# A change to a kernel

A Trainium2 kernel in raw Bass. Each change is traced through the code before it is run; then its result is given, and at the end why.

## The inputs

From the reference program:

~~~python
D_MODEL = 1024
BATCH = 1
SEQ = 256
DEPTH = 1
N_META = 16
GRID_W = 64
DN_HEADS = 4
DN_HEAD_DIM = 128
DN_WIDTH = DN_HEADS * DN_HEAD_DIM
DN_CHUNK = 64
CONV_W = 5
AT_Q_HEADS = 8
AT_KV_HEADS = 2
AT_HEAD_DIM = 64
AT_WIDTH = AT_Q_HEADS * AT_HEAD_DIM
AT_KV_WIDTH = AT_KV_HEADS * AT_HEAD_DIM
Q_BLOCK = 128
ROPE_THETA = 10000.0
ROPE_AXIS_DIM = AT_HEAD_DIM // 2
D_FF = 4 * D_MODEL
EPS = 1e-6
MIX_WIDTH = DN_WIDTH + AT_WIDTH
IN_SIZES = (DN_WIDTH, DN_WIDTH, DN_WIDTH, DN_WIDTH, 2 * DN_HEADS, 2 * DN_HEADS, AT_WIDTH, AT_KV_WIDTH, AT_KV_WIDTH)
IN_COLS = 4 * DN_WIDTH + 4 * DN_HEADS + AT_WIDTH + 2 * AT_KV_WIDTH
DEPTH_2 = 2
N_A_LAYERS = max(1, DEPTH_2 // 2)
N_B_LAYERS = DEPTH_2 - N_A_LAYERS
A_HEADS = D_MODEL // 128
A_HEAD_DIM = 64
A_V_DIM = 2 * A_HEAD_DIM
A_QK_WIDTH = A_HEADS * 2 * A_HEAD_DIM
A_V_WIDTH = A_HEADS * A_V_DIM
LAMBDA_INIT_BASE = 0.8
LAMBDA_INIT_AMP = 0.6
LAMBDA_INIT_RATE = 0.3
ROPE_THETA_2 = 500000.0
ROT_DIM = A_HEAD_DIM // 4
def setup_inputs(seed=0):
    out = dict(first_inputs(seed))
    for name, value in second_inputs(seed + 1).items():
        if name != "x":
            out[name + "_2"] = value
    return out
def setup_inputs(seed=0):
    import zlib
    import numpy as np
    out = dict(_drawn_inputs(seed))
    spreads = {}
    factors = {'dn_out_norm': 2.982,
     'q_norm': 8.0,
     'k_norm': 8.0,
     'norm_mix_post': 3.178,
     'norm_mlp_pre': 3.674,
     'norm_mlp_post': 3.456,
     'a_lambda_q2_2': 8.0,
     'a_lambda_k2_2': 8.0,
     'a_subln_g_2': 4.716,
     'kv_norm_g_2': 5.83,
     'mix_pre_g_2': 3.784,
     'mix_post_g_2': 3.576,
     'ffn_pre_g_2': 3.168,
     'ffn_post_g_2': 4.707,
     'a_lambda_q1_2': 64.0,
     'a_lambda_k1_2': 8.0}
    for name, (base, spread) in spreads.items():
        noise = np.random.default_rng([zlib.crc32(name.encode()), seed]).standard_normal(out[name].shape)
        drawn = base * np.exp(spread * noise) if base else spread * noise
        out[name] = __import__('jax').numpy.asarray(drawn.astype(out[name].dtype))
    for name, factor in factors.items():
        out[name] = (out[name] * factor).astype(out[name].dtype)
    return out
~~~

## The kernel

This version passes the check below. Parts that the changes do not touch are left out, as marked.

~~~python
from contextlib import ExitStack
import numpy as np
import concourse.bass as bass
from concourse import mybir
F32 = mybir.dt.float32
F32R = mybir.dt.float32r
ALU = mybir.AluOpType
ACT = mybir.ActivationFunctionType
AXX = mybir.AxisListType.X
ADD, SUB, MUL, MAX, POW = ALU.add, ALU.subtract, ALU.mult, ALU.max, ALU.pow
D = 1024
NEG = -1e30
EPS = 1e-6
NRAW, NHL, AHEAD = 3, 4, 3
CONST_COLS = dict(ident=128, ones=128, inclf=128, inclb=128, strf=128, strb=128, lm=896,
                  negz=384, negd=256, cos=64, sin=64, cos2=16, sin2=16)
COL_PARTS = ["norm_mix_pre", "norm_mlp_pre", "mix_pre0", "mix_pre1", "kv_norm", "ffn_pre0", "ffn_pre1"]
A_ORDER = [(0, 0), (0, 1), (1, 0), (1, 1), (0, 2), (2, 0), (2, 1), (1, 2), (3, 0), (3, 1), (2, 2), (3, 2)]
ROW_PARTS = dict(a_log=8, dt_bias=8, dn_out_norm=128, q_norm=64, k_norm=64, subln=128,
                 lq1=64, lq2=64, lk1=64, lk2=64)
def constants():
    j = np.arange(128)[:, None]
    i = np.arange(128)[None, :]
    f = lambda m: m.astype(np.float32)
    lm = [f((j // (2 * s) == i // (2 * s)) & (j // s != i // s)) for s in (1, 2, 4, 8, 16, 32, 64)]
    zero = np.zeros((128, 128), np.float32)
    strict = np.where(i > j, 0.0, NEG).astype(np.float32)
    causal = np.where(i <= j, 0.0, NEG).astype(np.float32)
    n = np.arange(256)
    fr = np.float32(10000.0) ** (-np.arange(16, dtype=np.float32) / np.float32(16))
    ang = np.concatenate([(n // 64).astype(np.float32)[:, None] * fr,
                          (n % 64).astype(np.float32)[:, None] * fr], axis=1)
    fr2 = np.float32(500000.0) ** (-np.arange(0, 16, 2, dtype=np.float32) / np.float32(16))
    ang2 = n.astype(np.float32)[:, None] * fr2
    tiles = lambda a: np.concatenate([a[:128], a[128:]], axis=1).astype(np.float32)
    parts = dict(ident=np.eye(128, dtype=np.float32), ones=zero + 1, inclf=f(i >= j), inclb=f(i <= j),
                 strf=f(i > j), strb=f(i < j), lm=np.concatenate(lm, 1),
                 negz=np.concatenate([strict, zero, strict], 1), negd=np.concatenate([zero, causal], 1),
# ... lines 39 to 45 stand in the diff
    def put(self, fn, waits, inc=True):
        self.items.append((fn, waits, (self.sem, 1) if inc else None))
        if inc:
            self.n += 1
            return (self.sem, self.n)
        return None
    def run(self, eng):
        seen = {}
        for fn, waits, inc in self.items:
            for sem, v in waits:
                if seen.get(sem.name, 0) < v:
                    eng.wait_ge(sem, v)
                    seen[sem.name] = v
            if fn is not None:
                ins = fn(eng)
                if inc is not None:
                    ins.then_inc(*inc)
def flat(ws):
    out = []
    for w in ws:
        if w is None:
# ... lines 67 to 69 left out
        else:
            out.append(w)
    return out
def program(nc, A, out):
    with ExitStack() as ctx:
        def sb(name, shape, dt=F32):
            return ctx.enter_context(nc.sbuf_tensor(name, shape, dt))
        def semaphore(name):
            return ctx.enter_context(nc.semaphore(name))
        PE, AC, DV, PO, SP = (Queue(semaphore(s)) for s in ("s_pe", "s_act", "s_dve", "s_pool", "s_sp"))
        ENG = (PE, AC, DV, PO)
        dma_n = {}
        def dma(o, i, sem, *w):
            dma_n[sem.name] = dma_n.get(sem.name, 0) + 16
            SP.items.append((lambda e: e.dma_start(o, i), flat(w), (sem, 16)))
# ... lines 85 to 93 left out
        def ts(q, o, a, s1, s2, op0, op1, *w):
            if op1 is None:
                return q.put(lambda e: e.tensor_scalar(o, a, s1, None, op0), flat(w))
            return q.put(lambda e: e.tensor_scalar(o, a, s1, s2, op0, op1), flat(w))
        def stt(o, a, s, b, op0, op1, *w):
            return DV.put(lambda e: e.scalar_tensor_tensor(o, a, s, b, op0, op1), flat(w))
# ... lines 100 to 109 left out
        PS = ctx.enter_context(nc.psum_tensor("PS", [128, 8, 512], F32))
        pf = [None] * 8
        CST = sb("CST", [128, sum(CONST_COLS.values())])
        COLS = sb("COLS", [128, 56 + 60])
        ROWS = sb("ROWS", [128, sum(ROW_PARTS.values())])
        H = sb("H", [128, 2, D])
        RAW = sb("RAW", [128, NRAW, 2048])
        WH = sb("WH", [128, NHL, 1024], F32R)
        WL = sb("WL", [128, NHL, 1024], F32R)
        UH = sb("UH", [128, 8, 272], F32R)
        UL = sb("UL", [128, 8, 272], F32R)
        MH = sb("MH", [128, 8, 256], F32R)
        ML = sb("ML", [128, 8, 256], F32R)
        WROW = sb("WROW", [128, D])
# ... lines 124 to 127 left out
        def small(n):
            sm_at[0] += n
            assert sm_at[0] <= 512
            return SM[:, sm_at[0] - n:sm_at[0]]
        at = [0]
        def scr(n, shape=None):
            at[0] += n
            assert at[0] <= NSCR, at[0]
            v = SCR[:, at[0] - n:at[0]]
            if shape is None:
                return v
            if len(shape) == 2:
                return v.rearrange("p (a b) -> p a b", a=shape[0])
            return v.rearrange("p (a b c) -> p a b c", a=shape[0], b=shape[1])
# ... lines 142 to 146 left out
        WCOL = {k: COLS[:, 8 * i:8 * i + 8] for i, k in enumerate(COL_PARTS)}
# ... lines 148 to 154 left out
        def bc(x, n, axis, p=128):
            v = x.unsqueeze(axis)
            shape = list(v.shape)
            shape[axis] = n
            return v.broadcast_to(shape)
# ... lines 160 to 162 left out
        t_x = [dma(H[:, c, :], x_tiles[:, c, :], s_h[c]) for c in range(2)]
        at[0] = 0
        XN, JK = scr(2 * D, (2, D)), scr(D)
# ... lines 166 to 178 left out
        def w_cols(w, c0, n, k=8):
            src = w.rearrange("(k p) c -> p k c", p=128)[:, :, c0:c0 + n]
            raws.append((src, k, n, "c"))
        def w_rows(w, k0, nk, c0, n):
            src = w.rearrange("(k p) c -> p k c", p=128)[:, k0:k0 + nk, c0:c0 + n]
            raws.append((src, nk, n, "r"))
# ... lines 185 to 223 left out
        halves = []
        for i, (src, a, b, kind) in enumerate(raws):
            if a * b < 2048:
                halves.append((i, None, a, b))
            elif kind == "c":
                halves += [(i, j, a, b // 2) for j in range(2)]
            else:
                halves += [(i, j, a // 2, b) for j in range(2)]
        raw_loaded, raw_read, hl_free = {}, {}, {}
        split_tok = {}
        at_half = [0, 0]
        pool_share = [2]
        def load_raw(i):
            if i < len(raws) and i not in raw_loaded:
                src, a, b, _ = raws[i]
                raw_loaded[i] = dma(raw_view(i % NRAW, a, b), src, s_raw[i % NRAW],
                                    raw_read.get(i - NRAW))
        def half_view(t, n):
            _, _, a, b = halves[n]
            return t[:, n % NHL, 0:a * b].rearrange("p (a b) -> p a b", a=a)
        def split(n):
            i, j, a, b = halves[n]
            src = raw_view(i % NRAW, raws[i][1], raws[i][2])
            if j is not None:
                src = src[:, :, b * j:b * j + b] if raws[i][3] == "c" else src[:, a * j:a * j + a, :]
            hi, lo = half_view(WH, n), half_view(WL, n)
            t = act(hi, src, ACT.Copy, raw_loaded[i], hl_free.get(n - NHL))
            q = PO if pool_share[0] and n % pool_share[0] == 0 else DV
            t = tt(q, lo, src, hi.bitcast(F32), SUB, t, hl_free.get(n - NHL))
            split_tok[n] = t
            raw_read.setdefault(i, []).append(t)
# ... lines 255 to 262 left out
        def half(held=0):
            n = at_half[1]
            while at_half[0] < min(n - held + AHEAD + 1, len(halves)):
                split(at_half[0])
                at_half[0] += 1
            at_half[1] += 1
            return n, half_view(WH, n), half_view(WL, n), split_tok[n]
# ... lines 270 to 273 left out
        def rstd(rs, ss, inv, *w):
            t = ts(PO, rs, ss, inv, EPS, MUL, ADD, *w, t_nh)
            return tt(PO, rs, rs, NH[0:rs.shape[0]].broadcast_to(list(rs.shape)), POW, t)
        def split_out(hi, lo, src, scale, *w):
            th = act(hi, src, ACT.Copy, *w, scale=scale)
            tl = stt(lo, src, scale, hi.bitcast(F32), MUL, SUB, th)
            return tl
        SSQ = small(24).rearrange("p (c n) -> p c n", c=3)
        t_junk = [None]
        def square_sum(acc, src, junk, *w):
            t_junk[0] = act(junk, src, ACT.Square, *w, t_junk[0], acc=acc)
            return t_junk[0]
        def root(o, s0, s1, t):
            t = ts(DV, o, s0, s1, D * EPS, ADD, ADD, t)
            return tt(PO, o, o, NH[0:o.shape[0]], POW, t, t_nh)
        SQD = float(D) ** 0.5
        cut = [slice(0, 512), slice(512, 1024)]
        def scale_rows(c, t_h, h=None, xn=None, p=128):
            h = H[:, c, :] if h is None else h
            xn = XN[:, c, :] if xn is None else xn
            q = SSQ[0:p, c, :]
            tq = [square_sum(q[:, 3 + i:4 + i], h[:, cut[i]], JK[0:p, cut[i]], t_h[i]) for i in range(2)]
            t = root(q[:, 5:6], q[:, 3:4], q[:, 4:5], tq)
            return [ts(DV, xn[:, cut[i]], h[:, cut[i]], q[:, 5:6], SQD, MUL, MUL, t, t_h) for i in range(2)]
        def features(tx, dests, t_free, meta=None):
            ready = []
            for k in range(8):
                b = 4 + k % 4
                for c in range(2):
                    t = tr(PS[:, b, 16 + 128 * c:144 + 128 * c], XN[:, c, 128 * k:128 * k + 128], idn,
                           pf[b], tx[c][k // 4], t_id, inc=(c == 1))
                lo_c = 16
                if meta is not None:
                    t = tr(PS[:, b, 0:16], XM[0:16, 128 * k:128 * k + 128], idn[0:16, 0:16], meta[k // 4], inc=True)
                    lo_c = 0
                for hi, lo, w in dests:
                    o0 = lo_c if hi.shape[2] == 272 else 0
                    t = split_out(hi[:, k, o0:], lo[:, k, o0:], PS[:, b, lo_c:272], w[:, k:k + 1], t, t_free, t_cols)
                pf[b] = t
# ... lines 313 to 334 stand in the diff
            yield
        def tile_features(c, dests, t_free, got, t_u):
            for k in range(8):
                b = 4 + k % 4
                t = tr(PS[:, b, 0:128], XN[:, c, 128 * k:128 * k + 128], idn, pf[b], got["x", c][k // 4], inc=True)
                for i, (hi, lo, w) in enumerate(dests):
                    o0 = hi.shape[2] - 256 + 128 * c
                    t = split_out(hi[:, k, o0:o0 + 128], lo[:, k, o0:o0 + 128], PS[:, b, 0:128], w[:, k:k + 1], t, t_free,
                                  t_cols)
# ... lines 344 to 378 stand in the diff
            toks = [[None, None], [None, None]]
            def part(i, c, piece, ms=(0, 1)):
                n, wh, wl, tw = piece
                k = ks[i]
                ah = acth[:, k, off + 128 * c:off + 128 * c + 128]
                al = actl[:, k, off + 128 * c:off + 128 * c + 128]
                first, fin = start and i == 0, i == len(ks) - 1
                for m in ms:
                    b = 2 * c + m
                    t = mm3(PS[:, b, :], ah, al, wh[:, 0, 512 * m:512 * m + 512], wl[:, 0, 512 * m:512 * m + 512],
                            first, stop and fin, tw, t_in[i], pf[b] if first else None, inc=(m == 1 or fin))
                    toks[c][m] = t
                if c == 1 and m == 1:
                    hl_free[n] = t
            for i in range(len(ks) - tail):
                while t_in[i] is None:
                    yield
                piece = half()
                part(i, 0, piece)
                part(i, 1, piece)
                yield
            while any(t is None for t in t_in):
                yield
            last = [(len(ks) - tail + i, half(i)) for i in range(tail)]
            for c in range(2):
                for m in range(2):
                    for i, piece in last:
                        part(i, c, piece, (m,))
            yield toks
        def run(gen):
            r = None
# ... lines 410 to 416 stand in the diff
            tf, free_f = {}, {}
            slot = lambda x, g: x[:, 2 * (g % 4):2 * (g % 4) + 2, :].rearrange("p a b -> p (a b)")
            def function(f1, f2, up, gate, t, old):
                if relu2:
                    t1 = act(f1, up, ACT.Relu, t, old)
                    return [tt(DV, f2, f1, up, MUL, t1, old)]
                t1 = act(f1, gate, ACT.Silu, t, old)
                return [t1, tt(DV, f2, f1, up, MUL, t1, t, old)]
# ... lines 425 to 431 stand in the diff
                pb = PS[:, c, :]
                t_f.append(function(FB[:, c, 0, 0:w], FB[:, c, 1, 0:w], pb if relu2 else pb[:, 256:512], pb[:, 0:256],
                                    tb[c], None))
                pf[c] = t_f[c]
            def first_turned():
                for g in range(lag):
                    b = 2 + g
                    for c in range(2):
                        for j in range(2):
                            t = tr(PS[:, b, 256 * j + 128 * c:256 * j + 128 * c + 128],
                                   FB[:, c, 1, 256 * g + 128 * j:256 * g + 128 * j + 128], idn, t_f[c], pf[b],
                                   inc=(c == 1 and j == 1))
                    tf[g] = pf[b] = halves_out(g, PS[:, b, :], t)
                tf[-1] = tf[-2] = tf[lag - 1]
            for g in range(lag, n + lag):
                if g < n:
                    bank = [4 + (g * nb + i) % 4 for i in range(nb)]
                    tp = []
                    for i in range(nb):
                        b = bank[i]
                        for m in range(2):
                            nn, wh, wl, tw = half()
                            for k in range(8):
                                t = mm3(PS[:, b, 256 * m:256 * m + 256], wh[:, k, :], wl[:, k, :],
                                        UH[:, k, 16:272], UL[:, k, 16:272], k == 0, k == 7,
                                        tw, t_u[k], pf[b], inc=(k == 7))
# ... lines 458 to 460 left out
                        tp.append(t)
# ... lines 462 to 466 left out
                toks = run(rows_out(MH, ML, 0, [2 * (p % 4), 2 * (p % 4) + 1], [tf[p]] * 2, p == 0, p == n - 1,
                                    tail=2 if p == n - 1 else 0))
                free_f[p] = toks
            return toks
        tx = [scale_rows(c, [t_x[c]] * 2) for c in range(2)]
        tm = scale_rows(2, [t_xm] * 2, HM[0:16, :], XM[0:16, :], 16)
        t_u = features(tx, [(UH, UL, WCOL["norm_mix_pre"])], None, meta=tm)
        start_first = everything()
        at[0] = 0
        ZS = WROW[:].rearrange("p (c n) -> p c n", c=2)
        CV = scr(12 * 272, (12, 272))
        KTOK, VTOK = scr(1024, (2, 4, 128)), scr(1024, (2, 4, 128))
        S = [scr(512, (4, 128)) for _ in range(2)]
        PAD = [SCR[:, at[0] + 276 * i:at[0] + 276 * i + 276] for i in range(3)]
        O = [scr(512, (4, 128)) for _ in range(2)]
        QS = scr(1024, (2, 8, 64))
        KVS = scr(3 * 256, (3, 256))
        grp = {(d, c): [scr(512, (4, 128)) for _ in range(5)] for c in range(2) for d in (0, 1)}
        base_gqa = at[0]
        KMT, VMT = scr(512, (4, 128)), scr(512, (4, 128))
        MT0, MDD, MM, MMT, MXT = [scr(128, (8, 16))[0:16] for _ in range(5)]
# ... lines 488 to 493 left out
        def turns(*gens):
            gens = list(gens)
            while gens:
                for g in list(gens):
                    try:
                        next(g)
                    except StopIteration:
                        gens.remove(g)
        def steps(n, gen):
            for i, _ in enumerate(gen):
# ... lines 504 to 509 left out
        n, wh, wl, tw = half()
        for k in range(8):
            t = mm3(PS[0:16, 0, 0:272], wh[:, k, :], wl[:, k, :], UH[:, k, :], UL[:, k, :], k == 0, k == 7,
                    tw, t_u[k], pf[0], inc=(k == 7))
# ... lines 514 to 521 left out
        def gates():
            for c, (t0, tn) in enumerate(tok_tile):
# ... lines 524 to 527 left out
            tb = act(BETA[:], BA[:, :, 0:8], ACT.Exp, t_ba, scale=-1.0)
            ta = tt(DV, G[:], BA[:, :, 8:16], bc(R["dt_bias"], 3, 1), ADD, t_ba, t_c)
            t = act(G2[:], G[:], ACT.Abs, ta)
            t = act(G2[:], G2[:], ACT.Exp, t, scale=-1.0)
            t = act(G2[:], G2[:], ACT.Ln, t, bias=ONEC)
            t = stt(G[:], G[:], 0.0, G2[:], MAX, ADD, t)
            t_g = stt(G[:], G[:], -1.0, bc(EAL, 3, 1), MUL, MUL, t, t_eal)
            tb = ts(DV, BETA[:], BETA[:], 1.0, None, ADD, None, tb)
            gate["beta"] = recip(BETA[:], BETA[:], tb)
# ... lines 537 to 539 left out
            for i, (d, c) in enumerate(grp):
# ... lines 541 to 543 left out
            for i, l in enumerate((incl[0], incl[1], past[0], past[1], C["ones"])):
# ... lines 545 to 555 left out
            for i, (d, c) in enumerate(grp):
# ... lines 557 to 565 left out
        for i in range(3):
            memset(DV, PAD[i][:, 0:2], 0.0, start_first)
            padz.append(memset(DV, PAD[i][:, 274:276], 0.0, start_first))
        cvt = [None] * 12
        pad_free = []
        def convs(blocks, hold=0):
# ... lines 572 to 575 left out
            for b in blocks:
                i = len(pad_free)
                n, wh, wl, tw = half()
                bank = 4 + i % 2
                for k in range(8):
                    t = mm3(PS[:, bank, 0:272], wh[:, k, :], wl[:, k, :], UH[:, k, :], UL[:, k, :], k == 0, k == 7,
                            tw, t_u[k], pf[bank], inc=(k == 7))
# ... lines 583 to 589 left out
                for j in range(1, 5):
                    t = stt(CV[:, b, :], pad[:, j:j + 272], CONVW[:, b, j:j + 1], CV[:, b, :], MUL, ADD, t)
                pad_free.append(t)
                late.append((b, t))
# ... lines 594 to 596 left out
            while late:
                silu()
            yield
        def token_rows(banks, ks, n_, dst, func, extra, u=None):
            tb = [None, None]
            uh, ul, off, tu = u or (UH, UL, 16, t_u)
            kk = 0
            for hh in range(8 // ks):
                n, wh, wl, tw = half()
                for k in range(ks):
                    for c in range(2):
                        tb[c] = mm3(PS[:, banks[c], 0:n_], uh[:, kk, off + 128 * c:off + 128 * c + 128],
                                    ul[:, kk, off + 128 * c:off + 128 * c + 128], wh[:, k, :], wl[:, k, :],
                                    kk == 0, kk == 7, tw, tu[kk], pf[banks[c]], inc=(k == ks - 1))
                    kk += 1
                hl_free[n] = tb[1]
                yield
            to = []
            for c in range(2):
                t = act(dst[c], PS[:, banks[c], 0:n_], func, tb[c], extra)
                pf[banks[c]] = t
                to.append(t)
# ... lines 619 to 621 left out
        def project_z():
            while not sqa_read:
                yield
            for r in token_rows((4, 5), 2, 512, [ZS[:, c, :] for c in range(2)], ACT.Silu, sqa_read):
                if r is not None:
                    t_z.extend(tt(PO, ZW[:, c], ZW[:, c], bc(R["dn_out_norm"], 4, 1), MUL, r[c], t_c) for c in range(2))
                yield
        def project_q():
            for r in token_rows((4, 5), 2, 512, [QS[:, c, :, :].rearrange("p a b -> p (a b)") for c in range(2)],
                                ACT.Copy, start_first):
                if r is not None:
                    t_q.extend(r)
                yield
        def project_kv():
# ... lines 636 to 638 left out
            pieces = [half(), half(1)]
            for c, (t0, tn) in enumerate(tok_tile):
                for hh, (n, wh, wl, tw) in enumerate(pieces):
                    for k in range(4):
                        kk = 4 * hh + k
                        tk[c] = mm3(where[c], UH[:, kk, t0:t0 + tn], UL[:, kk, t0:t0 + tn], wh[:, k, :], wl[:, k, :],
                                    kk == 0, kk == 7, tw, t_u[kk], pf[4], pf[5], inc=(k == 3))
                yield
            for n, _, _, _ in pieces:
                hl_free[n] = tk[2]
            for c, (t0, tn) in enumerate(tok_tile):
                t_kv.append(act(KVS[0:tn, c, :], where[c], ACT.Copy, tk, t_kv0, start_first))
# ... lines 651 to 663 left out
        def k_tokens():
            while cvt[7] is None:
                yield
            tr_ = []
            for c in range(3):
# ... lines 669 to 675 left out
                t = red(SSK[0:tn, c, 0:4], sq, ADD, t, t_s0)
                tr_.append(ts(DV, SSK[0:tn, c, 0:4], SSK[0:tn, c, 0:4], EPS, None, ADD, None, t))
# ... lines 678 to 682 left out
            t_nk.append(tt(PO, NK, SSK[:, :, 0:4], bc(bc(PH, 3, 1)[:, :, 0], 4, 2), POW, tr_, t_nh))
            yield
        def v_tokens():
            while cvt[11] is None:
# ... lines 687 to 694 left out
        def inverse(gh, M, MT, T0, XT, b, nl, p, t, nx):
            X = M
# ... lines 697 to 703 left out
            ta = tt(PO, X, every(idn), T0, SUB, t0, t1)
            yield
            t0 = tt(DV, XT, MT, every(LM[0]), MUL, tm, nx)
            tb = tt(DV, XT, every(idn), XT, SUB, t0)
            yield
            for l in range(1, nl):
                for h in range(gh):
                    t = mm(v[:, h, :], MT[:, h, :], X[:, h, :], True, True, tm, ta, pf[b], inc=(h == gh - 1))
                ty = tt(DV, T0, v, every(LM[l]), MUL, t, ta)
                pf[b] = ty
                yield
                for h in range(gh):
                    t = mm(v[:, h, :], XT[:, h, :], T0[:, h, :], True, True, ty, tb, pf[b], inc=(h == gh - 1))
                ta = tt(DV, X, X, v, SUB, t)
                pf[b] = ta
                yield
                if l < nl - 1:
                    for h in range(gh):
                        t = tr(v[:, h, :], X[:, h, :], idn[0:p, 0:p], ta, pf[b], inc=(h == gh - 1))
                    tb = act(XT, v, ACT.Copy, t)
                    pf[b] = tb
                    yield
            yield ta
        t_inv, t_m = {}, {}
        def weights(dst, d, c, v, t):
            b = [BETA[:, c, 4 * d + h:4 * d + h + 1] for h in range(4)]
            if d == 0:
                for h in range(4):
                    t = stt(dst[:, h, :], v[:, h, :], b[h], grp[d, c][1][:, h, :], MUL, MUL, t, t_bk, t_decay[d, c],
# ... lines 733 to 737 left out
        def groups_start(c, b):
            while not t_bk:
# ... lines 740 to 748 left out
        def group(d, c, b):
            T0, QK, X, MT, XT = grp[d, c]
            while (d, c) not in t_m:
# ... lines 752 to 754 left out
            for r in inverse(4, X, MT, T0, XT, b, 7, 128, t_m[d, c], [start_first, t_decay[d, c], t_m[d, c], t_nk]):
                if r is not None:
# ... lines 757 to 760 left out
        def q_products():
            while cvt[3] is None:
                yield
            SQ = QTT
            tq = tt(PO, SQ, CV[:, 0:4, 16:272], CV[:, 0:4, 16:272], MUL, cvt[0:4], tS[0], tS[1])
# ... lines 766 to 774 left out
            for c in range(2):
                for j in range(4):
                    t = mm(PS[:, 6, 4 * c + j:4 * c + j + 1], SQ[:, j, 128 * c:128 * c + 128], C["ones"][:, 0:1],
                           True, True, tq, t_c, pf[6], inc=True)
            t = pf[6] = ts(DV, SSK[:, 0:2, 4:8], PS[:, 6, 0:8].rearrange("p (c n) -> p c n", c=2), EPS, None, ADD, None,
# ... lines 780 to 782 left out
            t_rq.append(tt(DV, RQ2, RK[:, 0:2, 4:8], RK[:, 0:2, 4:8], MUL, t))
            yield
        tS, tO, t_o = {}, {}, []
        def meta_chunk(b0, b1):
            while not t_bk:
# ... lines 788 to 796 left out
            for r in inverse(8, MM, MMT, MT0, MXT, b0, 4, 16, t, [start_first, t_decay[2]]):
                if r is not None:
# ... lines 799 to 804 left out
            while t_vt[2] is None:
                yield
            tv = []
            for d in range(2):
# ... lines 809 to 814 left out
                tv.append(t)
# ... lines 816 to 825 left out
        def scan(d, b0, b1):
# ... lines 827 to 840 left out
            for c in order:
# ... lines 842 to 856 left out
                if c == order[0]:
                    for h in range(4):
                        t = mm(v0[:, h, :], MT[:, h, :], T0[:, h, :], True, True, tkd, tvn, pf[b0], inc=(h == 3))
                    for h in range(4):
                        ts_ = stt(S[d][:, h, :], S[d][:, h, :], col(d, c, 2)[:, h:h + 1], v0[:, h, :], MUL, ADD, t, tqs)
# ... lines 862 to 868 left out
                else:
                    tO[c] = tt(PO, O[c], O[c], XT, ADD, to, tO[c])
                tO[c] = tt(DV, O[c], O[c], v1, ADD, t, tO[c])
                pf[b1] = tO[c]
                yield
            t_o.append(d)
        at[0] = base_gqa
        QTT = scr(1024, (4, 256))
        SQA = WROW[:].rearrange("p (c h e) -> p c h e", c=2, h=8)
        KTT = scr(2 * 272, (2, 272))
        PT = [scr(512, (2, 256)) for _ in range(2)]
        PTM = [scr(256) for _ in range(2)]
# ... lines 881 to 884 left out
        def gqa_rows():
            while len(t_q) < 2 or len(t_kv) < 3:
                yield
            while t_vt[2] is None:
                yield
            SQS, RQ = small(16).rearrange("p (a b) -> p a b", a=2), small(16).rearrange("p (a b) -> p a b", a=2)
# ... lines 891 to 893 left out
            t = red(SQS, SQA, ADD, t)
            tq = rstd(RQ, SQS, 1.0 / 64, t)
            SK = SQA.rearrange("p a b c -> p (a b c)")[:, 0:384].rearrange("p (c h e) -> p c h e", c=3, h=2)
            t = tt(PO, SK, K_, K_, MUL, t_kv, t)
            t = red(SKS, SK, ADD, t)
            sqa_read.append(t)
            tk = rstd(RKA, SKS, 1.0 / 64, t)
            yield
            def rope(eng, x, c, nh, a, b, t, t_tmp):
                for ax in range(2):
# ... lines 904 to 912 left out
                    t4 = tt(eng, x2, x2, b, ADD, t4, t2)
# ... lines 914 to 917 left out
            for c in range(2):
                q = QS[:, c, :, :]
                t = tt(PO, q, q, bc(RQ[:, c, :], 64, 2), MUL, tq)
                t = tt(PO, q, q, bc(R["q_norm"], 8, 1), MUL, t)
                trope.append(rope(DV, q, c, 8, hf(TA, 8), hf(TB, 8), t, [t_vt, trope]))
# ... lines 923 to 931 left out
        def gqa_inputs():
            while not rows:
# ... lines 934 to 956 left out
        def gqa():
# ... lines 958 to 991 left out
            def values(h):
# ... lines 993 to 1000 left out
                if h % 2 == 1:
                    j = 4 + h // 2
                    t_mix[j] = pf[7] = split_out(MH[:, j, :], ML[:, j, :], PS[:, 7, 256:512], 1.0, t)
# ... lines 1004 to 1023 left out
        def o_norm():
            while len(t_o) < 2:
# ... lines 1026 to 1028 left out
            for c in range(2):
                t = tt(DV, ON[c], O[c], O[c], MUL, tO[c], free)
                t = red(SO[:, c, :], ON[c], ADD, t)
                t_n.append(tt(DV, SO[:, c, :], SO[:, c, :], RQ2[:, c, :], MUL, t, t_rq))
            t = rstd(RO, SO, 1.0 / 128, t_n)
            yield
            for c in range(2):
                t2 = tt(DV, RO[:, c, :], RO[:, c, :], RK[:, c, 4:8], MUL, t, t_rq)
                t2 = tt(DV, ON[c], O[c], bc(RO[:, c, :], 128, 2), MUL, t2)
                t_on.append(tt(DV, ON[c], ON[c], ZW[:, c], MUL, t2, t_z))
                yield
            for h in range(4):
                b = h % 4
                for c in range(2):
                    t = tr(PS[:, b, 128 * c:128 * c + 128], ON[c][:, h, :], idn, t_on[c], pf[b], inc=(c == 1))
                t_mix[h] = split_out(MH[:, h, :], ML[:, h, :], PS[:, b, 0:256], 1.0, t)
                pf[b] = t_mix[h]
                if h % 2 == 1:
                    yield
        turns(scan(0, 0, 1), scan(1, 2, 3), o_norm(), gqa())
        t_row = load_row("norm_mix_post", t_on)
# ... lines 1050 to 1060 stand in the diff
        VV = scr(2048, (2, 1024))
        QTT, KTT = scr(2048, (8, 256)), scr(2048, (8, 256))
        OS = scr(2048, (2, 8, 128))
        ES = [scr(512, (2, 256)) for _ in range(5)]
        AT = [scr(384) for _ in range(2)]
        RT = [scr(128, (2, 8, 8)) for _ in range(2)]
        SQO = scr(512, (2, 2, 128))
        LP = ES[0][:, 0, 0:128].rearrange("p (a b) -> p a b", a=2)
        LL = small(8)
        lq = ROWS[:, 400:528].rearrange("p (a b) -> p a b", a=2)
        lk = ROWS[:, 528:656].rearrange("p (a b) -> p a b", a=2)
        t = tt(PO, LP, lq, lk, MUL, t_h)
        t = red(LL[:, 0:2], LP, ADD, t)
        t = act(LL[:, 2:4], LL[:, 0:2], ACT.Exp, t)
        t = tt(DV, LL[:, 4:5], LL[:, 3:4], LL[:, 2:3], SUB, t)
        t_lam = memset(DV, LL[:, 6:7], 1.0)
        t_lam = [t_lam, ts(DV, LL[:, 7:8], LL[:, 4:5], -0.2, None, ADD, None, t)]
        MXD, RSD = small(32).rearrange("p (n i) -> p n i", i=2), small(32).rearrange("p (n i) -> p n i", i=2)
        SD_, RD_ = small(16).rearrange("p (a b) -> p a b", a=2), small(16).rearrange("p (a b) -> p a b", a=2)
# ... lines 1080 to 1086 stand in the diff
            for i, (p, g) in enumerate(A_ORDER):
                if i < 2:
                    continue
                bb = ((0, 1), (2, 3))[i % 2]
                dst = [QK[:, c, p, 256 * g:256 * g + 256] if g < 2 else VV[:, c, 256 * p:256 * p + 256] for c in range(2)]
                for r in token_rows(bb, 4, 256, dst, ACT.Copy, t_lam):
                    if r is not None:
                        t_pr[p, g] = r
                    else:
                        yield
        es_free, at_free, tqk, t_os = {}, {}, {}, {}
        def d_turned():
            t_rt = None
            for p in range(4):
                while (p, 1) not in t_pr:
                    yield
                x = QK[:, :, p, :].rearrange("p c (h e) -> p c h e", h=8)
                x1, x2 = x[:, :, :, 0:8], x[:, :, :, 8:16]
                cs = bc(C["cos2"].rearrange("p (c f) -> p c f", c=2), 8, 2)
                sn = bc(C["sin2"].rearrange("p (c f) -> p c f", c=2), 8, 2)
# ... lines 1107 to 1112 left out
                t4 = tt(PO, x2, x2, RT[1], ADD, t4, t2)
# ... lines 1114 to 1118 left out
                for g, dst in ((0, QTT), (1, KTT)):
# ... lines 1120 to 1127 left out
                    ts_.append(t)
                yield
                tqk[p] = ts_
        def d_heads():
            tm, te, tn, tat = {}, {}, {}, {}
            def scores(n):
# ... lines 1134 to 1139 left out
                t = stt(e, PS[:, 4:6, 0:nk], 0.125, bc(C["negd"][:, 256 - nk:256], 2, 1), MUL, ADD, t,
# ... lines 1141 to 1148 left out
            def norms(n):
# ... lines 1150 to 1154 left out
                tn[n] = stt(e[:, 0, :], e[:, 0, :], RSD[:, n, 0:1], e[:, 1, :], MUL, ADD, t)
# ... lines 1156 to 1176 left out
            for n in range(21):
                if n < 16:
                    while n // 4 not in tqk:
# ... lines 1180 to 1187 left out
                if n >= 5 and n % 2 == 1:
                    while ((n - 5) // 4, 2) not in t_pr:
# ... lines 1190 to 1192 left out
        def d_norms():
            t_sq = None
            for p in range(4):
                while p not in t_os:
# ... lines 1197 to 1200 left out
                t_sq = red(SD_[:, :, hs], SQO, ADD, t_sq)
                t = rstd(RD_[:, :, hs], SD_[:, :, hs], 1.0 / 128, t_sq)
                yield
                ts_ = {(c, h): stt(OS[:, c, h, :], OS[:, c, h, :], RD_[:, c, h:h + 1], R["subln"], MUL, MUL, t)
                       for h in range(2 * p, 2 * p + 2) for c in range(2)}
                yield
                yield
                for h in range(2 * p, 2 * p + 2):
                    b = 4 + h % 2
                    for c in range(2):
                        t = tr(PS[:, b, 128 * c:128 * c + 128], OS[:, c, h, :], idn, ts_[c, h], pf[b], inc=(c == 1))
                    t_mix[h] = split_out(MH[:, h, :], ML[:, h, :], PS[:, b, 0:256], 0.8, t)
                    pf[b] = t_mix[h]
                yield
        def out_product(toks):
            for r in rows_out(MH, ML, 0, list(range(8)), t_mix, True, True, tail=2):
                if r is not None:
                    toks.extend(r)
                yield
        pool_share[0] = 2
# ... lines 1221 to 1230 stand in the diff
        VS = scr(2048, (2, 1024))
        OT = scr(2048, (8, 256))
        ZM = [scr(384) for _ in range(8)]
        LS = [scr(384) for _ in range(8)]
        t_qk, t_vs = {}, {}
        def s_project(p):
            def turned(which):
                dst, uh, ul, off, tu = ((QTT, UH, UL, 16, t_u), (KTT, MH, ML, 0, t_ukv))[which]
                for m in range(2 * p, 2 * p + 2):
                    b = m % 2
                    n, wh, wl, tw = half()
                    for k in range(8):
                        t = mm3(PS[:, b, 0:256], wh[:, k, :], wl[:, k, :], uh[:, k, off:off + 256],
                                ul[:, k, off:off + 256], k == 0, k == 7, tw, tu[k], pf[b], inc=(k == 7))
                    hl_free[n] = t
# ... lines 1246 to 1252 stand in the diff
            yield from turned(1)
            for r in token_rows((2, 3), 4, 256, [VS[:, c, 256 * p:256 * p + 256] for c in range(2)], ACT.Copy, None,
                                u=(MH, ML, 0, t_ukv)) if p >= 2 else ():
                if r is not None:
                    t_vs[p] = r
                else:
                    yield
            if p == 3:
                t_end.extend(everything())
            yield from turned(0)
        ls_free, taa = {}, {}
        t_ot = [None] * 8
        def s_heads():
            tzm, tsp = {}, {}
            def scores(h):
                b = 5 - h % 2
                hp = 64 * (h % 2)
                j = h // 2
                qk = [t_qk[0, j], t_qk[1, j]]
                mm(PS[:, b, 0:256], KTT[hp:hp + 64, j, 0:128], QTT[hp:hp + 64, j, :], True, True, qk, pf[b])
                t = mm(PS[:, b, 256:384], KTT[hp:hp + 64, j, 128:256], QTT[hp:hp + 64, j, 128:256], True, True, inc=True)
                z, l = ZM[h % 8], LS[h % 8]
                t = stt(z, PS[:, b, 0:384], 0.125, C["negz"], MUL, ADD, t, taa.get(h - 8))
# ... lines 1276 to 1278 left out
            def log(h):
                z, l = ZM[h % 8], LS[h % 8]
                t = act(l, l, ACT.Ln, tzm[h], bias=ONEC)
                tsp[h] = stt(l, z, 0.0, l, MAX, ADD, t)
            def sums(h):
# ... lines 1284 to 1288 left out
                t = stt(z, PS[:, b, 0:384], -1.0, z, MUL, ADD, t)
                pf[b] = t
                taa[h] = act(l, z, ACT.Exp, t)
            def values(h):
# ... lines 1293 to 1300 left out
                if h % 2 == 1:
                    if t_end:
                        t_mix[j] = pf[b] = split_out(MH[:, j, :], ML[:, j, :], PS[:, b, 0:256], 1.0, t, t_end)
                    else:
                        t_ot[j] = pf[b] = act(OT[:, j, :], PS[:, b, 0:256], ACT.Copy, t)
            for p in range(5):
                while p < 4 and (0, 2 * p + 1) not in t_qk:
# ... lines 1308 to 1314 left out
                        values(4 * p - 6 + i)
                    yield
                for h in range(4 * p, min(4 * p + 4, 16)):
                    log(h)
                yield
        t_end, t_mix = [], [None] * 8
        def o_split():
            while not t_end:
                yield
            ready = [j for j in range(8) if t_ot[j] is not None]
            for j in ready:
                th = act(MH[:, j, :], OT[:, j, :], ACT.Copy, t_ot[j], t_end)
                t = tt(DV, ML[:, j, :], OT[:, j, :], MH[:, j, :].bitcast(F32), SUB, th, t_end)
                if j % 2 == 1:
                    yield
                t_mix[j] = t
        def projections():
            for p in range(4):
                yield from s_project(p)
        pool_share[0] = 2
# ... lines 1335 to 1344 stand in the diff
            s_o = semaphore(f"s_out{c}")
            t = dma(out_tiles[:, c, :], H[:, c, :], s_o, t_h[c])
            SP.items.append((None, [t], None))
        block = ctx.enter_context(nc.Block())
        @block.sync
        def _(e):
            SP.run(e)
        @block.tensor
        def _(e):
            PE.run(e)
        @block.scalar
        def _(e):
            AC.run(e)
        @block.vector
        def _(e):
            DV.run(e)
        @block.gpsimd
        def _(e):
            PO.run(e)
def kernel(**inp):
# ... lines 1365 to 1368 left out
    cols = [col(a["norm_mix_pre"][0]), col(a["norm_mlp_pre"][0]), col(a["mix_pre_g_2"][0]), col(a["mix_pre_g_2"][1]),
# ... lines 1370 to 1384 left out
    for k, v in arrays.items():
        v = np.ascontiguousarray(v)
        feed["in_" + k] = v
        aps[k] = nc.dram_tensor("in_" + k, list(v.shape), F32, kind="ExternalInput").ap()
    out = nc.dram_tensor("out_0", [256, D], F32, kind="ExternalOutput").ap()
# ... lines 1390 to 1392 left out
~~~

## The check

Each version is built for the chip and then run in the instruction-level simulator with its race detector on. The run must end, and the outputs must be finite and agree with the reference within bounds. A version can fail by a data race, a semaphore race, a deadlock, NaN or inf, wrong values, a read of memory that it has not written, or a refusal by the build. The simulator fills memory that was never written with NaN and refuses most reads of bytes that still belong to an earlier tile.

## Change 1, to the kernel above

~~~diff
--- before.py
+++ after.py
@@ -39,7 +39,7 @@
                  cos=tiles(np.cos(ang.astype(np.float64))), sin=tiles(np.sin(ang.astype(np.float64))),
                  cos2=tiles(np.cos(ang2.astype(np.float64))), sin2=tiles(np.sin(ang2.astype(np.float64))))
     return np.ascontiguousarray(np.concatenate([parts[k] for k in CONST_COLS], axis=1))
-ORDER = "000" "1" "0" "1" "00" "1" "as" "a1a" "a1as" "a1aa" "s" + 8 * "b" + "s"
+ORDER = "0000101010" "aa1aa1" "ps" "aa1aa1" "p" "bb" "s" "bbpbbpbb" "pppp"
 class Queue:
     def __init__(self, sem):
         self.sem, self.n, self.items = sem, 0, []
@@ -313,22 +313,23 @@
                 ready.append(t)
             return ready
         def tile_chain(c, t_mm, t_row, t_h, got, last):
-            b, q = (2 * c, 2 * c + 1), SSQ[:, c, :]
-            ta = square_sum(q[:, 0:1], PS[:, b[0], :], JK[:, cut[0]], t_mm[0])
-            td = stt(XN[:, c, cut[1]], PS[:, b[1], :], SQD, WROW[:, cut[1]], MUL, MUL, t_mm[1], t_row, t_h)
-            ta2 = square_sum(q[:, 1:2], PS[:, b[1], :], JK[:, cut[1]], td)
-            td2 = stt(XN[:, c, cut[0]], PS[:, b[0], :], SQD, WROW[:, cut[0]], MUL, MUL, ta, t_row, t_h)
-            pf[b[0]], pf[b[1]] = td2, ta2
-            yield
-            t = root(q[:, 2:3], q[:, 0:1], q[:, 1:2], [ta, ta2])
-            yield
-            got["h", c] = th = [stt(H[:, c, cut[i]], XN[:, c, cut[i]], q[:, 2:3], H[:, c, cut[i]], MUL, ADD, t, td, td2)
-                                for i in range(2)]
-            yield
+            q, ta, td, th, tq = SSQ[:, c, :], [], [], [], []
+            for i in range(2):
+                b = 2 * c + i
+                ta.append(square_sum(q[:, i:i + 1], PS[:, b, :], JK[:, cut[i]], t_mm[i]))
+                pf[b] = stt(XN[:, c, cut[i]], PS[:, b, :], SQD, WROW[:, cut[i]], MUL, MUL, ta[i], t_row, t_h)
+                td.append(pf[b])
+                yield
+            t = root(q[:, 2:3], q[:, 0:1], q[:, 1:2], ta)
+            yield
+            for i in range(2):
+                th.append(stt(H[:, c, cut[i]], XN[:, c, cut[i]], q[:, 2:3], H[:, c, cut[i]], MUL, ADD, t, td[i]))
+                if not last:
+                    tq.append(square_sum(q[:, 3 + i:4 + i], H[:, c, cut[i]], JK[:, cut[i]], th[i]))
+                yield
+            got["h", c] = th
             if last:
                 return
-            tq = [square_sum(q[:, 3 + i:4 + i], H[:, c, cut[i]], JK[:, cut[i]], th[i]) for i in range(2)]
-            yield
             t = root(q[:, 5:6], q[:, 3:4], q[:, 4:5], tq)
             yield
             got["x", c] = [ts(DV, XN[:, c, cut[i]], H[:, c, cut[i]], q[:, 5:6], SQD, MUL, MUL, t, th) for i in range(2)]
@@ -344,35 +345,42 @@
                     t_u[i][k][c] = t
                 pf[b] = t
                 yield
-        def more_splits():
-            while at_half[0] < min(at_half[1] + NHL, len(halves)):
+        def more_splits(end):
+            while at_half[0] < end:
                 split(at_half[0])
                 at_half[0] += 1
                 yield
-        def between(toks, t_row, t_h, dests):
-            got, t_u = {}, [[[None, None] for k in range(8)] for d in dests]
-            strands = {str(c): tile_chain(c, toks[c], t_row, t_h, got, not dests) for c in range(2)}
-            for c in range(2):
-                strands["ab"[c]] = tile_features(c, dests, toks, got, t_u)
-            strands["s"] = more_splits()
-            for x in ORDER if dests else "000111":
-                next(strands[x], None)
-            return [got[k] for k in got], t_u
-        def tile_by_tile(act_h, act_l, off, t_in):
-            pieces = [half(i) for i in range(4)]
-            tb = []
+        def tile_by_tile(act_h, act_l, off, t_in, tb):
+            pieces = []
             for c in range(2):
                 t0 = off + 128 * c
-                for i, (n, wh, wl, tw) in enumerate(pieces):
+                for i in range(4):
+                    if c == 0:
+                        pieces.append(half(i))
+                    n, wh, wl, tw = pieces[i]
                     for k in range(4):
                         kk = 4 * (i % 2) + k
+                        assert t_in[kk][c] is not None
                         t = mm3(PS[:, c, 256 * (i // 2):256 * (i // 2) + 256], act_h[:, kk, t0:t0 + 128],
                                 act_l[:, kk, t0:t0 + 128], wh[:, k, :], wl[:, k, :], kk == 0, kk == 7, tw, t_in[kk][c],
                                 pf[c], inc=(k == 3))
                     if c == 1:
                         hl_free[n] = t
-                tb.append(t)
-            return tb
+                    if i == 3:
+                        tb.append(t)
+                    yield
+        def between(toks, t_row, t_h, dests):
+            got, t_u, tb = {}, [[[None, None] for k in range(8)] for d in dests], []
+            strands = {str(c): tile_chain(c, toks[c], t_row, t_h, got, not dests) for c in range(2)}
+            if dests:
+                hi, lo, _ = dests[0]
+                strands["p"] = tile_by_tile(hi, lo, hi.shape[2] - 256, t_u[0], tb)
+                strands["s"] = more_splits(at_half[1] + NHL)
+            for c in range(2):
+                strands["ab"[c]] = tile_features(c, dests, toks, got, t_u)
+            for x in ORDER if dests else "000010011111":
+                next(strands[x], None)
+            return [got[k] for k in got], t_u, tb
         def load_row(name, *w):
             return dma(WROW[:], A[name].partition_broadcast(128), s_r, *w)
         def rows_out(acth, actl, off, ks, t_in, start, stop, tail=0):
@@ -410,7 +418,7 @@
             for x in gen:
                 r = x if x is not None else r
             return r
-        def mlp(kind, n, t_u):
+        def mlp(kind, n, t_u, tb):
             relu2 = kind == "relu2"
             nb, lag = (1, 2) if relu2 else (2, 1)
             toks = None
@@ -425,7 +433,6 @@
             def halves_out(g, src, t):
                 th = act(slot(MH, g), src, ACT.Copy, t, free_f.get(g - 4))
                 return tt(DV, slot(ML, g), src, slot(MH, g).bitcast(F32), SUB, th, free_f.get(g - 4))
-            tb = tile_by_tile(UH, UL, 16, t_u)
             w = 512 if relu2 else 256
             t_f = []
             for c in range(2):
@@ -1050,11 +1057,11 @@
         toks = run(rows_out(MH, ML, 0, list(range(8)), t_mix, True, True, tail=2))
         for q in (AC, DV, PO):
             q.items.append((None, flat(everything()), None))
-        t_h, (t_u,) = between(toks, t_row, None, [(UH, UL, WCOL["norm_mlp_pre"])])
+        t_h, (t_u,), tb = between(toks, t_row, None, [(UH, UL, WCOL["norm_mlp_pre"])])
         t_row = load_row("norm_mlp_post", t_h)
         pool_share[0] = 0
-        toks = mlp("relu2", 16, t_u)
-        t_h, (t_u,) = between(toks, t_row, t_h, [(UH, UL, WCOL["mix_pre0"])])
+        toks = mlp("relu2", 16, t_u, tb)
+        t_h, (t_u,), tb = between(toks, t_row, t_h, [(UH, UL, WCOL["mix_pre0"])])
         t_row = load_row("mix_post0", t_h)
         at[0] = base_norm
         QK = scr(4096, (2, 4, 512))
@@ -1080,7 +1087,7 @@
         t_pr = {}
         t_mix = [None] * 8
         def d_project():
-            for c, t in enumerate(tile_by_tile(UH, UL, 16, t_u)):
+            for c, t in enumerate(tb):
                 t_pr[0, 0] = t_pr[0, 1] = t_pr.get((0, 0), []) + [act(QK[:, c, 0, :], PS[:, c, :], ACT.Copy, t, t_lam)]
                 pf[c] = t_pr[0, 0][c]
             yield
@@ -1221,10 +1228,10 @@
         toks = []
         turns(after(d_project, lambda: out_product(toks)), d_turned(), d_heads(), d_norms())
         pool_share[0] = 0
-        t_h, (t_u,) = between(toks, t_row, t_h, [(UH, UL, WCOL["ffn_pre0"])])
+        t_h, (t_u,), tb = between(toks, t_row, t_h, [(UH, UL, WCOL["ffn_pre0"])])
         t_row = load_row("ffn_post0", t_h)
-        toks = mlp("swiglu", 11, t_u)
-        t_h, (t_ukv, t_u) = between(toks, t_row, t_h, [(MH, ML, WCOL["kv_norm"]), (UH, UL, WCOL["mix_pre1"])])
+        toks = mlp("swiglu", 11, t_u, tb)
+        t_h, (t_ukv, t_u), tb = between(toks, t_row, t_h, [(MH, ML, WCOL["kv_norm"]), (UH, UL, WCOL["mix_pre1"])])
         t_row = load_row("mix_post1", t_h)
         at[0] = base_norm
         QTT, KTT = scr(2048, (8, 256)), scr(2048, (8, 256))
@@ -1246,7 +1253,7 @@
                     t_qk[which, m] = pf[b] = act(dst[:, m, :], PS[:, b, 0:256], ACT.Copy, t)
                     yield
             if p == 0:
-                for c, t in enumerate(tile_by_tile(MH, ML, 0, t_ukv)):
+                for c, t in enumerate(tb):
                     t_vs[0] = t_vs[1] = t_vs.get(0, []) + [act(VS[:, c, 0:512], PS[:, c, :], ACT.Copy, t, t_h)]
                     pf[c] = t_vs[0][c]
                 yield
@@ -1335,10 +1342,10 @@
         toks = []
         turns(after(projections, lambda: out_product(toks)), s_heads(), o_split())
         pool_share[0] = 0
-        t_h, (t_u,) = between(toks, t_row, t_h, [(UH, UL, WCOL["ffn_pre1"])])
+        t_h, (t_u,), tb = between(toks, t_row, t_h, [(UH, UL, WCOL["ffn_pre1"])])
         t_row = load_row("ffn_post1", t_h)
-        toks = mlp("swiglu", 11, t_u)
-        t_h, _ = between(toks, t_row, t_h, [])
+        toks = mlp("swiglu", 11, t_u, tb)
+        t_h, _, _ = between(toks, t_row, t_h, [])
         assert at_half[1] == len(halves)
         out_tiles = out.rearrange("(c p) d -> p c d", p=128)
         for c in range(2):
~~~

### Trace

1. Hunks in order.
- ORDER: new strand string with letters 0, 1, a, b, p, s.
- `tile_chain`: per-half loops. Banks 2c and 2c+1; SSQ, JK, XN, H, WROW.
- `more_splits(end)`: fixed limit.
- `tile_by_tile`: a generator filling `tb`. Banks 0 and 1; WH/WL slots; `hl_free`.
- `between`: adds strand "p" and returns `tb`; the final order is "000010011111".
- `mlp`, `d_project` and `s_project` take `tb` from `between`. The calls unpack three values.

2. Does each strand advance far enough? `tile_chain` yields after half 0 (1), half 1 (2), root (3), th0 (4), th1 (5), second root (6) and x (7). `got["h", c]` is set on the 6th next, `got["x", c]` on the 7th. "0000101010" holds seven 0s and three 1s, so x of tile 0 exists before the first "a". "aa1aa1" twice brings "1" to 7 and "a" to 8. The first "b" follows that, so `got["x", 1]` exists. "b" counts 2+2+2+2 = 8. "p" counts 1+1+2+4 = 8, which is 2 tiles × 4 pieces. All strands complete.

3. Does `assert t_in[kk][c] is not None` hold? First p: c=0, i=0, kk 0..3, after four a's, so k 0..3 are set. Second p: kk 4..7, after eight a's. Third and fourth p: c=0, i=2 and 3, kk 0..7, set. Fifth to eighth: c=1 after eight b's. `tb.append(t)` runs at i=3 for c=0 (4th p) and c=1 (8th p), so `tb` has two tokens, each from a matmul with `inc=(k == 3)`.

4. The final call has no dests. "000010011111" has six 0s and six 1s. The sixth next assigns `got["h", c]` and returns, and `next(..., None)` absorbs the stop. Key 0 is inserted before key 1, because the sixth 0 comes before the last five 1s. `t_h[c]` in the output DMA is therefore the matching tile's list. With dests, `got` also holds x entries, but those uses only flatten them as waits.

5. PSUM banks 0 and 1: does p write while chain 0 still reads? Chain 0 sets `pf[b] = stt(... ta[i], t_row, t_h)` for banks 0 and 1 on its first two nexts, long before p. The stt waits on the Square of the same bank, so `pf` covers both the ScalarE and the VectorE read. The matmul passes `pf[c]`: p of tile 0 waits on bank 0's stt, p of tile 1 on bank 1's. Chain 1 reads banks 2 and 3, and the transposes use 4 to 7. No two engines share a bank unordered.

6. Has-written bits in bank 0: columns 0:256 finish over i=0,1 before columns 256:512 start at i=2. The transposes placed between them go to other banks. As the Trainium skill's PSUM page says, a first-matmul flag clears bits of the bank but not data, so the finished group survives.

7. The stt lost `t_mm[1]` as a direct wait. `ta[i]` comes from `square_sum(..., t_mm[i])`, and the stt for bank i waits `ta[i]`, so the order after the matmul is transitive. Token m covers bank 2c+m, since `inc=(m == 1 or fin)` is true at fin for both. While bank 2c is read, PE may still write bank 2c+1, which is a different bank.

8. XN, H and SSQ hazards. `th[i]` waits `t, td[i]`, where `td[i]` wrote XN's half i. `tq[i]` reads H's half i after `th[i]`. The x write to XN waits the second root and both th, whose stt instructions are the other XN readers. A later `between` overwrites XN only after `ta`, which waits PE tokens issued after all transposes; the TensorE page says matmuls complete in program order. JK writes are chained by `t_junk`. Root reads q columns 0,1 after both `ta`, and 3,4 after both `tq`.

9. WROW: `load_row` waits `t_h`, containing both th lists, each after its td, which are the WROW readers. All are covered.

10. Weight slots. Let n0 be `at_half[1]` at entry. The first p calls `half(0)`, with limit n0+4; `half(1)` has n = n0+1 and limit (n0+1)-1+4 = n0+4, and the same holds for 2 and 3. So n0..n0+3 fill the four slots and nothing overwrites a held piece. Each split waits `hl_free.get(n - NHL)`, the consumers n0-4..n0-1, whose entries `rows_out` sets at `c == 1 and m == 1` before `between` begins. Both "s" steps have end n0+4 and find nothing left to split. The next half after `between` splits n0+4.., whose `hl_free[n0..]` is set by the c==1 p steps.

11. Could interleaving close a cycle? Every wait uses a token already created, including those of splits, raw loads and transposes, and each queue is in order, so dependencies only point backwards. Raw DMAs precede `load_row` on SP; they wait on earlier splits, not on `load_row`. The call to `load_raw` is in left-out lines, so nothing is claimed about it beyond the unchanged piece order.

12. `pool_share[0]` is still 2 during the first `between`, so even pieces subtract on PO. That is SBUF only, legal for GpSimd, and waits `t, hl_free`. The `everything()` barrier stands before it on PO.

13. UH columns: p reads tile 0 at 16..143 while b writes 144..271; disjoint. For kv_norm `hi.shape[2] - 256` is 0 with MH/ML, and `t_u[0]` is that destination's list, matching the former call. The old readers of UH/MH are covered by `t_free = toks`.

14. Do consumers of `tb` collide with work no longer behind them? `tb[0]` no longer follows the last two of tile 1's transposes. `function(FB[:, c...], ..., tb[c], None)` writes FB, QK is at `base_norm`, and VS waits `t, t_h`. If FB or base_norm scratch aliased XN, a write after `tb[0]` could meet a transpose reading XN[:,1]. FB's and `base_norm`'s definitions are left out. XN and JK serve every `between` beside `at[0] = base_norm`, which suggests they lie below it. No printed line shows an alias. Banks 0 and 1 stay untouched until `pf[c]` is set: `d_project` is first in `turns`, and `s_project(0)` evacuates before `turned`.

15. Weighing: counts, assertions, slots, banks and scratch chains all close. The riskiest new access is the p matmul into bank 0 while the chains still run, closed by `pf[c]` holding the stt that waits `ta[i]`. The residual risk is FB's unseen placement. The forecast is a pass.

Verdict before the run: it passes the check (chance of passing: 88 in 100).

### Result

The version passed the check.

## Why change 1 passed

A near version failed with a data race:

~~~text
RaceCondition: Single-core race (core 0)
READ(WL) without proper synchronization with prior op WRITE(WL) which is Pool instruction #105, but this READ is only synchronized with Pool instructions through #104.
Prior Instruction I-12138 :  PL TensorTensor wait:S[s_act]>=213 out=[dt.float32r@WL_set:[[4096, 128], [1, 1024]]] in=[dt.float32@RAW_set+128:[[6144, 128], [256, 8], [1, 128]], dt.float32@WH_set:[[4096, 128], [1, 1024]]] op=AluOpType.subtract  update:S[s_pool]++1
[cut]
~~~

From that version to this one (the hunks that bear on the fault; 2 others are left out):

~~~diff
--- before.py
+++ after.py
@@ -40,5 +40,5 @@
                  cos2=tiles(np.cos(ang2.astype(np.float64))), sin2=tiles(np.sin(ang2.astype(np.float64))))
     return np.ascontiguousarray(np.concatenate([parts[k] for k in CONST_COLS], axis=1))
-ORDER = "000" "1" "0" "1" "00" "1" "aas" "a1aap" "1a1as" "pb1apb" "sbpbbpbbb" "pppp"
+ORDER = "0000101010" "aa1aa1" "ps" "aa1aa1" "p" "bb" "s" "bbpbbpbb" "pppp"
 class Queue:
     def __init__(self, sem):
@@ -345,6 +346,6 @@
                 pf[b] = t
                 yield
-        def more_splits():
-            while at_half[0] < min(at_half[1] + NHL, len(halves)):
+        def more_splits(end):
+            while at_half[0] < end:
                 split(at_half[0])
                 at_half[0] += 1
@@ -374,8 +376,8 @@
                 hi, lo, _ = dests[0]
                 strands["p"] = tile_by_tile(hi, lo, hi.shape[2] - 256, t_u[0], tb)
-                strands["s"] = more_splits()
+                strands["s"] = more_splits(at_half[1] + NHL)
             for c in range(2):
                 strands["ab"[c]] = tile_features(c, dests, toks, got, t_u)
-            for x in ORDER if dests else "000111":
+            for x in ORDER if dests else "000010011111":
                 next(strands[x], None)
             return [got[k] for k in got], t_u, tb
~~~

The tightest place is the reuse of weight slots. `tile_by_tile` holds four pieces n0..n0+3 in the four slots (`NHL` is 4), and sets `hl_free[n]` only when c is 1. `rows_out` ends with `tail=2`, which leaves splits made up to n0+1. The first "p" calls `half(0)` and makes n0+2 and n0+3.

The "s" after it is bound by `more_splits(at_half[1] + NHL)`, an argument evaluated once, before any "p". That gives n0+4, so nothing more is split.

The near version recomputed `at_half[1] + NHL` at each step. Its second "s" follows one "p", so the limit was n0+5. `split(n0+4)` wrote the slot of piece n0. `hl_free.get(n - NHL)` was still None, so the write had no wait on the readers of the held piece, and the later c=1 matmuls kept the old token `tw`. Its third "s" follows three "p"s and in the same way split n0+5 into the slot of piece n0+1.

The message fits: a READ of WL is synchronized with Pool only through #104, while Pool subtract #105 wrote WL. Its source starts at `RAW_set+128` with rows of 128, so it is the second half of a raw; n0..n0+3 fill two raws, so #105 is likely the split of n0+5 rather than of n0+4. The reading matmul is then likely a c=1 one of piece n0+1; the message cuts it off. By the code, changing `ORDER` alone would not remove this race: the new string with the old limit would also split n0+4 after the first "p" (not run). The rule is the code's own slot accounting, confirmed by the message.

On a chip. No chip run of this version is shown, and a pass in the simulator leaves that open.

The trace in hindsight. The forecast was right. Step 10 decided it: the fixed end n0+4, `half(i)` holding the limit at n0+4, and both "s" steps finding nothing to split. Step 10 did not name what a moving limit would do, namely an absent `hl_free` entry read as no wait. Step 14 partly guessed at the placement of FB and `base_norm`, and step 11 left `load_raw` open, since those lines are left out. The pass settles both doubts for the simulator only.

To carry over. When a prefetch generator is interleaved with a consumer that holds several ring slots, check that its limit is fixed before the consumer advances its counter, and that the `hl_free` entry a split looks up already exists when the split is emitted.
